# A change to a kernel

A Trainium2 kernel in raw Bass. Each change is traced through the code before it is run; then its result is given, and at the end why.

## The inputs

From the reference program:

~~~python
D_MODEL = 1024
BATCH = 1
SEQ = 256
DEPTH = 2
N_A = DEPTH // 2
N_B = DEPTH - N_A
GLA_HEADS = 4
GLA_QK = D_MODEL // 2
GLA_V = D_MODEL
GLA_HEAD_K = GLA_QK // GLA_HEADS
GLA_HEAD_V = GLA_V // GLA_HEADS
GATE_RANK = 16
GATE_TAU = 16.0
GLA_CHUNK = 64
GLA_IN = 2 * GLA_QK + 2 * GLA_V + GATE_RANK
SB_HEADS = 16
SB_HEAD_DIM = D_MODEL // SB_HEADS
BLOCK_Q = 128
D_FF = 4 * D_MODEL
DEEPNORM_ALPHA = (2.0 * DEPTH) ** 0.25
DEEPNORM_BETA = (8.0 * DEPTH) ** -0.25
LN_EPS = 1e-5
RMS_EPS = 1e-6
HEAD_DIM = 64
N_FOX_HEADS = D_MODEL // (2 * HEAD_DIM)
N_RET_HEADS = D_MODEL // (2 * HEAD_DIM)
FOX_WIDTH = N_FOX_HEADS * HEAD_DIM
RET_WIDTH = N_RET_HEADS * HEAD_DIM
MIX_WIDTH = FOX_WIDTH + RET_WIDTH
D_FF_2 = -(-8 * D_MODEL // (3 * 128)) * 128
CONV_WIDTH = 3
PLE_DIM = 256
Q_BLOCK = 128
RET_CHUNK = 128
ROPE_BASE = 10000.0
NORM_EPS = 1e-6
GN_EPS = 1e-5
IN_SIZES = (FOX_WIDTH, FOX_WIDTH, FOX_WIDTH, N_FOX_HEADS, RET_WIDTH, RET_WIDTH, RET_WIDTH, RET_WIDTH)
def setup_inputs(seed=0):
    out = dict(first_inputs(seed))
    for name, value in second_inputs(seed + 1).items():
        if name != "x":
            out[name + "_2"] = value
    return out
def setup_inputs(seed=0):
    import zlib
    import numpy as np
    out = dict(_drawn_inputs(seed))
    spreads = {}
    factors = {'gla_b_a': 4.48,
     'gla_norm_g': 8.0,
     'forget_bias_2': 25.52,
     'conv_b_2': 8.0,
     'ple_norm_w_2': 5.037}
    for name, (base, spread) in spreads.items():
        noise = np.random.default_rng([zlib.crc32(name.encode()), seed]).standard_normal(out[name].shape)
        drawn = base * np.exp(spread * noise) if base else spread * noise
        out[name] = __import__('jax').numpy.asarray(drawn.astype(out[name].dtype))
    for name, factor in factors.items():
        out[name] = (out[name] * factor).astype(out[name].dtype)
    return out
~~~

## The kernel

This version passes the check below. Parts that the changes do not touch are left out, as marked.

~~~python
import concourse.bass as bass
from concourse import mybir
from contextlib import ExitStack
import numpy as np
S = 256
D = 1024
NT = D // 128
FF = 4096
FF2 = 2816
DEPTH = 2
CW = 2048
N_UP = FF // 256
# ... lines 13 to 15 left out
LN_EPS, RMS_EPS = 1e-5, 1e-6
# ... lines 17 to 24 left out
C_MLP[1] = C_SB_O + 4
C_B2 = C_MLP[1] + 2 * N_UP
PER_B2 = 14 + 4 + 3 * N_FF + 1 + 4
C_IN = [C_B2 + PER_B2 * n for n in range(DEPTH)]
# ... lines 29 to 36 stand in the diff
FREE = dict(gla_in=0, mlp0=12, sb_in=12 + N_UP, mlp1=24 + N_UP, in0=24 + 2 * N_UP, in1=38 + 2 * N_UP)
ZERO = dict(ffn0=0, ffn1=1)
H_OF = {1: 0, 7: 4, 11: 6}
PV = dict(ln_g=0, ln_b=32, b_a=64, gla_g=68, attn_w=70, ffn_w=86, ple_w=102, fin_w=118, conv_w=126,
          conv_b=126 + 6 * FT)
NPV = 126 + 8 * FT
CONST = dict(ident=0, ones=128, blk=384, tri=512, neg=640, scan=768, mask=1024, cos=1408, sin=1664, eps=1920, fold=1922)
NCONST = 1930
def build_program(nc, xT, xtok, lnp, wstream, wa1, wa2, wf, fbias, pT, params, consts, decay, fin, out):
# ... lines 46 to 48 left out
    with ctx:
        def sb(name, shape, dt=f32):
            return ctx.enter_context(nc.sbuf_tensor(name, shape, dt))
        def sem(name):
            return ctx.enter_context(nc.semaphore(name))
        raw = sb("raw", [128, RAW, CW])
        whi = sb("whi", [128, SPLIT, CW], f32r)
        wlo = sb("wlo", [128, SPLIT, CW], f32r)
# ... lines 57 to 60 left out
        sq = sb("sq", [128, NT, S])
# ... lines 62 to 65 left out
        hhi = sb("hhi", [128, 3, 2, S], f32r)
        hlo = sb("hlo", [128, 3, 2, S], f32r)
# ... lines 68 to 75 left out
        r_col = sb("r_col", [128, 2])
        ln_st = sb("ln_st", [128, 2, 5])
# ... lines 78 to 86 left out
        ones = const("ones", 128)
# ... lines 88 to 96 left out
        yf, sqf, qf, kf, gf, hf = (flat(t) for t in (y, sq, qT, kT, gT, hT))
# ... lines 98 to 101 left out
        fin_gain = misc[:, 0:1024]
# ... lines 103 to 108 left out
        acc = ctx.enter_context(nc.psum_tensor("acc", [128, NT, S], f32))
        ring = ctx.enter_context(nc.psum_tensor("ring", [128, 4, 512], f32))
        def bank(i):
            return ring[:, i, :]
        def acc_bank(i):
            return acc[:, 2 * i:2 * i + 2, :].rearrange("p t s -> p (t s)")
# ... lines 115 to 117 left out
        hi_made, lo_made = sem("hi_made"), sem("lo_made")
        chunk_used = sem("chunk_used")
# ... lines 120 to 127 left out
        out_made, out_in = sem("out_made"), sem("out_in")
        acc_zero, acc_done, out_done = sem("acc_zero"), sem("acc_done"), sem("out_done")
        xh_made, x_made, h_made = sem("xh_made"), sem("x_made"), sem("h_made")
        y_made, mean_done, yc_made = sem("y_made"), sem("mean_done"), sem("yc_made")
        sq_made, var_done, rs_made = (sem(n) for n in ("sq_made", "var_done", "rs_made"))
        up_half, half_cross, half_sum, half_sq, half_hid = (sem("last_" + n) for n in ("up", "cross", "sum", "sq", "hi"))
# ... lines 134 to 137 left out
        p_hi, p_lo, sig_made = sem("p_hi"), sem("p_lo"), sem("sig_made")
        wf_made, r_col_done, r_col_copied = sem("wf_made"), sem("r_col_done"), sem("r_col_copied")
        silu_made, sq_summed = sem("silu_made"), sem("sq_summed")
        z_scaled, gelu_scaled = sem("z_scaled"), sem("gelu_scaled")
# ... lines 142 to 149 stand in the diff
        dve_own, act_own, pool_own = sem("dve_own"), sem("act_own"), sem("pool_own")
        (a1_done, a1_copied, gate_done, g_ln, g_cum, g_exp, g_kend, g_dec, g_attd, g_attc, g_attm, g_ktd, g_ktc,
         g_ud, g_st, g_od, g_sq, g_var, g_rs) = (sem("gla_" + n) for n in (
             "a1_done", "a1_copied", "gate_done", "ln", "cum", "exp", "kend", "dec", "attd", "attc", "attm",
             "ktd", "ktc", "ud", "st", "od", "sq", "var", "rs"))
# ... lines 155 to 162 left out
        r_swap, r_rdy, r_s, r_m, r_o, r_vs, r_vc, r_sq, r_var, r_rs = (
            sem("ret_" + n) for n in ("swap", "rdy", "s", "m", "o", "vs", "vc", "sq", "var", "rs"))
        def tok(t, half):
            return slice(t * D + half * 512, t * D + half * 512 + 512)
        def ln_bank(n, t, half):
            return acc_bank(2 * t + half) if n % 2 else bank(2 * t + half)
# ... lines 169 to 197 left out
            def sync(self, ins):
                self.need(self.mark(ins))
        block = ctx.enter_context(nc.Block())
        @block.sync
        def _(sp):
# ... lines 203 to 208 left out
            with sp.Fori(1, N_CHUNKS // RAW) as m:
                for j in range(RAW):
                    sp.wait_ge(lo_made, m * RAW + (j + 1 - RAW))
                    sp.dma_start(raw[:, j, :], wstream[m * RAW + j]).then_inc(raw_in[j], 16)
# ... lines 213 to 219 stand in the diff
        def cross_half(b):
            return ring[:, b:b + 2, 256:512]
        def main_half(b):
            return ring[:, b:b + 2, 0:256]
        def split_hi(act, c, m=0, per=RAW):
            if c >= N_CHUNKS:
                return
            act.wait_ge(raw_in[c % RAW], m * (16 * per // RAW) + 16 * (c // RAW + 1))
            if c >= SPLIT:
                act.wait_ge(chunk_used, m * per + (c - SPLIT + 1))
            act.copy(whi[:, c % SPLIT, :], raw[:, c % RAW, :]).then_inc(hi_made, 1)
        def split_lo(dve, c, m=0, per=RAW):
            if c >= N_CHUNKS:
                return
            dve.wait_ge(hi_made, m * per + (c + 1))
            if c >= SPLIT:
                dve.wait_ge(chunk_used, m * per + (c - SPLIT + 1))
            dve.tensor_tensor(wlo[:, c % SPLIT, :], raw[:, c % RAW, :], whi[:, c % SPLIT, :].bitcast(f32),
                              ALU.subtract).then_inc(lo_made, 1)
        @block.tensor
        def _(pe):
            def three(o, l1, l2, r1, r2, start, stop, **kw):
                pe.matmul(o, l1, r1, start=start, stop=False, **kw)
                pe.matmul(o, l1, r2, start=False, stop=False, **kw)
                return pe.matmul(o, l2, r1, start=False, stop=stop, **kw)
            def gemm(c, b, x_need=None, m=0, between=None):
                pe.wait_ge(lo_made, m * RAW + (c + 1))
                wh, wl = whi[:, c % SPLIT, :], wlo[:, c % SPLIT, :]
# ... lines 248 to 265 left out
            def rows_wide(c, b, second, ts=(0, 1), X=None, before_second_bank=None):
                wh, wl = whi[:, c % SPLIT, :], wlo[:, c % SPLIT, :]
                by_parts = c == C_SB_IN + 1
                pe.wait_ge(*((second_lo, 1) if by_parts else (lo_made, c + 1)))
                for t in ts:
                    at = slice(t * 128, t * 128 + 128)
# ... lines 272 to 276 left out
                    for i in range(4):
                        if by_parts and t == 0 and i == 2:
                            pe.wait_ge(lo_made, c + 1)
# ... lines 280 to 288 left out
            def second_gemm():
                for kk in range(NT):
                    if kk % 4 == 0:
                        pe.wait_ge(*((lo_made, 2) if kk else (half_lo, 1)))
# ... lines 293 to 297 left out
            def first_gemm():
# ... lines 299 to 301 left out
                for q in range(4):
                    pe.wait_ge(*((piece_lo, q + 1) if q < 3 else (lo_made, 1)))
# ... lines 304 to 310 left out
            def wide_gemm(c, b, x_need=None, mc=0, between=None, by_halves=False):
                pe.wait_ge(lo_made, mc + (c + 1))
                wh, wl = whi[:, c % SPLIT, :], wlo[:, c % SPLIT, :]
# ... lines 314 to 338 left out
            def wide_half(c, X, t):
                at = slice(t * 128, t * 128 + 128)
                if t == 0:
                    pe.wait_ge(lo_made, c + 1)
                wh, wl = whi[:, c % SPLIT, :], wlo[:, c % SPLIT, :]
# ... lines 344 to 356 left out
            def query_half(t, ks):
                c, X, at = C_IN[0], 6, slice(t * 128, t * 128 + 128)
                if t == 0 and ks[0] == 0:
                    pe.wait_ge(lo_made, c + 1)
                wh, wl = whi[:, c % SPLIT, :], wlo[:, c % SPLIT, :]
# ... lines 362 to 374 left out
            def rows_half(n, c, t, half, l1, l2, first, last, ks=range(2)):
                o, wh, wl = ln_bank(n, t, half), whi[:, c % SPLIT, :], wlo[:, c % SPLIT, :]
                for k in range(2):
                    w = slice(k * D + half * 512, k * D + half * 512 + 512)
                    at = slice(t * 128, t * 128 + 128)
                    pe.matmul(o, l1[:, k, at], wh[:, w], start=first and k == 0, stop=False, skip_group_check=True)
                    pe.matmul(o, l1[:, k, at], wl[:, w], start=False, stop=False, skip_group_check=True)
                    mm = pe.matmul(o, l2[:, k, at], wh[:, w], start=False, stop=last and k == 1, skip_group_check=True)
                return mm
# ... lines 384 to 386 left out
            def turn(n, t, src):
                for half in range(2):
                    in_two = t == 1 and half == 0
                    pe.wait_ge(*((first_h, n + 1) if in_two else (ln_h, 4 * n + 2 * t + half + 1)))
                    for f in range(4):
# ... lines 392 to 394 left out
                        at = t * D + half * 512 + f * 128
# ... lines 396 to 584 left out
            def turned_keys():
# ... lines 586 to 591 left out
                for t in range(2):
                    tok = slice(t * 128, t * 128 + 128)
# ... lines 594 to 697 left out
            def out_rows(j, t):
                if t == 0:
                    pe.wait_ge(lo_made, C_SB_O + j + 1)
# ... lines 701 to 730 left out
            for L in range(DEPTH):
                X = 6 + 4 * L
                def forget_logits():
                    if L == 0:
                        pe.wait_ge(wf_made, 1)
                    pe.wait_ge(y_made, 4 * 3 * L + 4)
# ... lines 737 to 741 left out
                def scale_column():
                    pe.wait_ge(rs_made, 3 * L + 1)
# ... lines 744 to 777 left out
                def fox_values(p):
# ... lines 779 to 781 left out
                    value_pair(p, p * 128, sqf[:, 768:1152], sqf[:, 1152:1536]).then_inc(f_o, 2)
# ... lines 783 to 801 left out
                for i in range(RET_H // 2 + 1):
# ... lines 803 to 814 left out
                    if i >= 1:
# ... lines 816 to 819 left out
                        W0, W1 = (sqf[:, (g % 4) * 384:(g % 4) * 384 + 384] for g in (h, h + 1))
                        value_pair(4 + i - 1, 512 + h * 64, W0, W1).then_inc(r_o, 2)
                def variances():
                    for e in range(2):
                        pe.wait_ge(r_sq, 2 * L + e + 1)
                        pe.wait_ge(x_made, 4 * (X + 1) + e + 1)
                        pe.matmul(acc_bank(e), blk, yf[:, 1024 + e * 512:1536 + e * 512], start=True,
# ... lines 827 to 831 left out
                for j in range(4):
                    if j == 3:
                        pe.wait_ge(rs_made, 3 * L + 3)
                    gemm(C_GATE[L] + j, j, X + 3 if j == 0 else None)
# ... lines 836 to 857 stand in the diff
                    for t in range(2):
                        for f in range(4):
                            mm = pe.transpose(acc_bank(2 * t + half)[:, f * 128:f * 128 + 128],
                                              hT[:, 4 * half + f, t * 128:t * 128 + 128], ident)
# ... lines 862 to 887 stand in the diff
            for q in range(4):
                act.dma_start(pair(hT, q), xT[:, 2 * q:2 * q + 2, :]).then_inc(x_in[q], 16)
            def x_high(X, src, waits):
                for j in range(4):
# ... lines 892 to 895 left out
            def squares(n, src, made, base, last=False):
                for j in range(4):
                    act.wait_ge(made, base + j + 1)
                    if last and j == 3:
                        for t in (6, 7):
                            act.activation(sq[:, t, :], src[:, t, :], ACT.Square).then_inc(sq_made, 1)
                    else:
                        act.activation(pair(sq, j), pair(src, j), ACT.Square).then_inc(sq_made, 1)
            def power(r, psum, scale, eps):
                own.sync(act.activation(r, psum, ACT.Ln, bias=eps_col[eps], scale=scale))
                return act.activation(r, r, ACT.Exp, scale=-0.5)
            def inverse_root(n, psum, eps):
                act.wait_ge(var_done, n + 1)
                power(rs1, psum, 1 / D, eps).then_inc(rs_made, 1)
            def layer_norm(n, X, last=False):
                def scale(t):
                    act.wait_ge(ln_mean, 2 * n + t + 1)
                    st = ln_st[:, t, :]
                    own.sync(act.activation(gf[:, 0:1024], yf[:, t * D:t * D + D], ACT.Square, bias=st[:, 2:3],
                                            accum_out=st[:, 3:4]))
# ... lines 916 to 942 left out
                def ahead_high(part):
                    c = (C_GLA_O + 3, C_MLP[0] + 2 * N_UP - 1, C_SB_O + 3, C_MLP[1] + 2 * N_UP - 1)[n] + AHEAD
                    if part == 0:
                        act.wait_ge(raw_in[c % RAW], 16 * (c // RAW + 1))
                        act.wait_ge(chunk_used, c - SPLIT + 1)
# ... lines 948 to 962 left out
                if last:
# ... lines 964 to 967 left out
                    act.copy(hT[:, 2:4, 128:256], four(second_part(n))[:, 2:4, :]).then_inc(y_made, 2)
                    keep(1, 1).then_inc(y_made, 2)
            def load_gb(n):
                act.dma_start(gains(n), lnp[n]).then_inc(gb_in, 16)
            def weighted_high(n, w, i0, j):
                act.wait_ge(y_made, 4 * n + j + 1)
# ... lines 974 to 978 left out
            def evacuate(c, n, dest, between, first_row, rows_done):
                for j in range(n):
                    split_hi(act, c + j + AHEAD)
                    row = j - first_row
                    if row in (1, 3):
                        b = j % 4 - 1
                        act.wait_ge(v_half, rows_done + row // 2 + 1)
                        act.copy(v_rows(0, row // 2), bank(b)).then_inc(gemm_free, 1)
                        act.wait_ge(chunk_used, c + j + 1)
                        act.copy(v_rows(1, row // 2), bank(b + 1)).then_inc(gemm_free, 1)
                    elif row not in (0, 2):
                        act.wait_ge(chunk_used, c + j + 1)
                        d, func, scale = dest(j)
                        act.activation(d, two(bank(j % 4)), func, scale=scale).then_inc(gemm_free, 1)
# ... lines 993 to 999 left out
            def mlp(n):
# ... lines 1001 to 1004 left out
                def high(i, m=0):
                    s = i % 3
                    act.wait_ge(hid_sq, m * 6 + (h0 + i + 1))
                    act.copy(hhi[:, s, :, :], pair(qT, s)).then_inc(hid_hi, 1)
# ... lines 1009 to 1028 left out
                def last_high(t):
                    act.wait_ge(*((hid_sq, h0 + i + 1) if t else (half_sq, n + 1)))
                    act.copy(hhi[:, s, t, :], qT[:, 2 * s + t, :]).then_inc(hid_hi if t else half_hid, 1)
# ... lines 1032 to 1037 left out
                act.wait_ge(chunk_used, c - SPLIT + 1)
                act.copy(whi[:, c % SPLIT, half(0)], raw[:, c % RAW, half(0)]).then_inc(first_half_hi, 1)
                act.copy(whi[:, c % SPLIT, half(1)], raw[:, c % RAW, half(1)]).then_inc(hi_made, 1)
            def ffn(L):
# ... lines 1042 to 1047 left out
                def a_crossed(c, i, m=0):
                    act.wait_ge(chunk_used, m * RAW + (c + 1))
                    act.copy(two(yf[:, 0:512]), cross_half(0)).then_inc(a_cross, 1)
                def g_crossed(c, i, m=0):
                    act.wait_ge(chunk_used, m * RAW + (c + 1))
                    act.copy(two(yf[:, 512:1024]), cross_half(2)).then_inc(g_cross, 1)
# ... lines 1054 to 1126 left out
            def inverse_root_of_o(h):
                act.wait_ge(g_var, h + 1)
                power(rs[:, h * 256:h * 256 + 256], bank(2 + h % 2)[:, 0:256], 1 / 256, RMS_EPS).then_inc(g_rs, 1)
# ... lines 1130 to 1181 left out
            for p in range(6):
# ... lines 1183 to 1188 left out
                act.activation(d, two(bank(p % 2)), func, scale=scale).then_inc(gemm_free, 1)
# ... lines 1190 to 1208 left out
            for L in range(DEPTH):
                X = 6 + 4 * L
# ... lines 1211 to 1225 left out
                def p_high():
                    act.wait_ge(p_in, 16 * (L + 1))
                    act.copy(hhi[:, 2, :, :], two(gf[:, 1024:1536])).then_inc(p_hi, 1)
# ... lines 1229 to 1231 left out
                act.copy(r_col[:, :], acc[:, 4, 0:2]).then_inc(r_col_copied, 1)
# ... lines 1233 to 1240 left out
                def v_evacuate(j, part):
                    act.wait_ge(r_col_copied, L + 1)
                    act.wait_ge(gemm_free, FREE[f"in{L}"] + j - 1)
                    for t in range(2):
# ... lines 1245 to 1248 left out
                        act.activation(v_rows(t, part), bank(t), ACT.Copy, scale=r_col[:, t:t + 1]).then_inc(gemm_free, 1)
                for j in range(4, 14):
# ... lines 1251 to 1254 left out
                    if i < FOX_H and i % 2 == 0:
                        for h in (i, i + 1):
# ... lines 1257 to 1259 left out
                            act.activation(P[:, 128:384], P[:, 128:384], ACT.Exp, bias=st[:, 3:4],
                                           accum_out=st[:, 5:6]).then_inc(f_e, 1)
                    elif i < FOX_H:
                        for h in (i - 1, i):
# ... lines 1264 to 1266 left out
                            act.copy(sqf[:, 768 + (h % 2) * 384:1152 + (h % 2) * 384],
                                     bank(2 + h % 2)[:, 0:384]).then_inc(f_tc, 1)
# ... lines 1269 to 1280 left out
                for j in range(2):
                    act.wait_ge(r_o, RET_H * L + 4 * j + 4)
                    act.activation(pair(y, 2 + j), pair(acc, 2 + j), ACT.Square).then_inc(r_sq, 1)
                for j in range(2):
                    act.wait_ge(r_var, 2 * L + j + 1)
                    power(rs[:, j * 512:j * 512 + 512], acc_bank(j), 1 / 64, GN_EPS).then_inc(r_rs, 1)
                split_hi(act, C_OUT[L] + 1 + AHEAD)
# ... lines 1288 to 1290 left out
                for j in (2, 3):
                    split_hi(act, C_OUT[L] + j + AHEAD)
                for j in range(4):
                    weighted_high(3 * L + 1, "ffn_w", 8 * L, j)
# ... lines 1295 to 1301 stand in the diff
                load_exp_ln()
                if L + 1 == DEPTH:
                    break
                split_hi(act, C_GATE[L] + AHEAD)
                squares_of_h(3 * L + 2)
                split_hi(act, C_GATE[L] + 1 + AHEAD)
                inverse_root(3 * L + 2, bank(3)[:, 0:S], RMS_EPS)
                for j in range(4):
                    if 1 <= j < 3:
                        split_hi(act, C_GATE[L] + j + 1 + AHEAD)
                    act.wait_ge(z_scaled, 4 * L + j + 1)
                    z = kf[:, j * 512:j * 512 + 512]
                    act.activation(z, z, ACT.Sigmoid).then_inc(sig_made, 1)
                if L + 1 < DEPTH:
                    act.wait_ge(chunk_used, C_GATE[L] + 4)
                    for j in range(4):
                        weighted_high(3 * L + 3, "attn_w", 8 * L + 8, j)
                        if j == 1:
                            split_hi(act, C_GATE[L] + 4 + AHEAD)
                load_exp_ln()
            def gate_made(t, half):
                act.activation(kf[:, tok(t, half)], bank(2 * half + t), ACT.Sigmoid,
                               scale=r_col[:, t:t + 1]).then_inc(sig_made, 1)
            def token_sum(t, half):
                act.wait_ge(y_made, 4 * 6 + 2 * half + t + 1)
                return act.activation(sqf[:, tok(t, half)], qf[:, tok(t, half)], ACT.Square,
                                      accum_out=ln_st[:, t, half:half + 1])
            def token_root(t):
# ... lines 1330 to 1344 stand in the diff
                gate_made(t, 0)
            split_hi(act, C_END[3])
            for t in range(2):
                token_sum(t, 0).then_inc(end_sum, 1)
# ... lines 1349 to 1363 stand in the diff
            own = Own(dve, dve_own)
            def low_columns(c, a, b):
                return dve.tensor_tensor(wlo[:, c % SPLIT, a:b], raw[:, c % RAW, a:b], whi[:, c % SPLIT, a:b].bitcast(f32),
                                         ALU.subtract)
# ... lines 1368 to 1374 left out
            def layer_norm(n, X, last=False):
                dest = yf if last else hf
                def residual(t, half):
# ... lines 1378 to 1381 left out
                    return own.mark(dve.scalar_tensor_tensor(yf[:, tok(t, half)], hf[:, tok(t, half)], ALPHA,
                                                             ln_bank(n, t, half), ALU.mult, ALU.add,
                                                             accum_out=ln_st[:, t, half:half + 1]))
                def centre(t):
                    st = ln_st[:, t, :]
                    dve.tensor_scalar(st[:, 2:3], st[:, 0:1], st[:, 1:2], -1 / D, ALU.add, ALU.mult).then_inc(ln_mean, 1)
# ... lines 1388 to 1391 left out
                def normed(t, half, centred):
# ... lines 1393 to 1395 left out
                    at = half * 512
                    if t == 1 and half == 0:
                        dve.scalar_tensor_tensor(dest[:, D:D + 256], hf[:, D:D + 256], ln_st[:, 1, 4:5],
                                                 gains(n)[:, D:D + 256], ALU.mult, ALU.add).then_inc(first_h, 1)
                        at = 256
                    to = slice(t * D + at, t * D + half * 512 + 512)
                    dve.scalar_tensor_tensor(dest[:, to], hf[:, to], ln_st[:, t, 4:5],
                                             gains(n)[:, D + at:D + half * 512 + 512], ALU.mult,
                                             ALU.add).then_inc(ln_h, 1)
# ... lines 1405 to 1436 left out
                dve.wait_ge(gb_in, 16 * (n + 1))
# ... lines 1438 to 1444 left out
                if n % 2:
                    low_columns(ahead, 1536, 2048).then_inc(lo_made, 1)
# ... lines 1447 to 1471 left out
            def sum_squares(n):
# ... lines 1473 to 1475 left out
                dve.tensor_tensor(sq[:, 0, :], sq[:, 0, :], sq[:, 1, :], ALU.add).then_inc(sq_summed, 1)
            def mlp(n):
                c0, free, h0 = C_MLP[n], FREE[f"mlp{n}"], N_UP * n
                def hidden(i, m=0):
                    s = i % 3
                    dve.wait_ge(hid_cross, m * 6 + (h0 + i + 1))
                    dve.tensor_tensor(pair(kT, s), main_half(2 * (i % 2)), pair(qT, s), ALU.add).then_inc(gemm_free, 1)
# ... lines 1483 to 1504 left out
                def last_sum(t):
                    dve.wait_ge(*((hid_cross, h0 + i + 1) if t else (half_cross, n + 1)))
                    dve.tensor_tensor(kT[:, 2 * s + t, :], main_half(2 * (i % 2))[:, t, :], qT[:, 2 * s + t, :],
                                      ALU.add).then_inc(gemm_free if t else half_sum, 1)
# ... lines 1509 to 1527 left out
                dve.wait_ge(chunk_used, c - SPLIT + 1)
# ... lines 1529 to 1539 left out
            def ffn(L):
# ... lines 1541 to 1543 left out
                def a_part(c, i, m=0):
                    s = i % 2
                    at, half = yf[:, 1024:1536], yf[:, 0:512]
# ... lines 1547 to 1551 left out
                def conv(i, m=0):
                    s = i % 2
                    dve.wait_ge(a_copied, m * 2 + (b + i + 1))
                    for step in range(3):
                        for t in range(2):
                            o = kf[:, s * 512 + t * 256:s * 512 + t * 256 + 256]
                            at = s * 516 + t * 258 + 2 - step
# ... lines 1559 to 1672 left out
            for n in range(3):
                dve.wait_ge(g_ud, max(n + 1, 2))
                for h in range(GLA_H):
                    u = acc_bank(2 * (n % 2) + h // 2)[:, (h % 2) * 256:(h % 2) * 256 + 256]
                    at = n * 1024 + h * 256
# ... lines 1678 to 1763 left out
            def add_to_h(j, psum):
                dve.tensor_tensor(pair(hT, j), pair(hT, j), psum, ALU.add).then_inc(y_made, 1)
            for L in range(DEPTH):
                X = 6 + 4 * L
                sum_squares(3 * L)
                if L == 0:
                    dve.wait_ge(q_cross, 1)
                    dve.tensor_tensor(pair(qT, 0), acc_main(), pair(kT, 3), ALU.add).then_inc(q_sum, 1)
# ... lines 1772 to 1775 left out
                dve.wait_ge(rs_made, 3 * L + 1)
# ... lines 1777 to 1790 left out
                own.sync(dve.tensor_tensor_scan(cum[:, 2, :], cst[0:FOX_H, CONST["ones"]:CONST["ones"] + S], cum[:, 1, :],
                                                0.0, ALU.mult, ALU.add))
# ... lines 1793 to 1805 left out
                def centre_values():
                    dve.wait_ge(gemm_free, FREE[f"in{L}"] + 12)
                    by_head = v[:, :, 512:1024].rearrange("p t (h d) -> p t h d", d=64)
                    dve.tensor_reduce(v_sum[:, :, :], by_head, mybir.AxisListType.X, ALU.add).then_inc(r_vs, 1)
# ... lines 1810 to 1814 left out
                def rotary(n):
# ... lines 1816 to 1819 left out
                    dve.tensor_tensor(t, t, turned, ALU.add).then_inc(r_rdy, 1)
# ... lines 1821 to 1896 left out
                for j in range(4):
                    if j < 2:
                        split_lo(dve, C_GATE[L] + j + 1 + AHEAD)
                    if j == 0:
                        dve.wait_ge(rs_made, 3 * L + 3)
                    dve.wait_ge(chunk_used, C_GATE[L] + j + 1)
                    dve.tensor_tensor(pair(kT, j), two(bank(j)), wide(rs1, 2), ALU.mult).then_inc(z_scaled, 1)
                    if j == 2:
                        split_lo(dve, C_GATE[L] + 3 + AHEAD)
                for j in range(4):
                    dve.wait_ge(*((proj_done, 3 * L + j + 1) if j < 3 else (chunk_used, C_PROJ[L] + 1)))
                    dve.wait_ge(sig_made, 4 * L + j + 1)
                    own.sync(dve.tensor_tensor(pair(kT, j), pair(kT, j), pair(acc, j), ALU.mult))
                    add_to_h(j, pair(kT, j))
                    if j and L + 1 < DEPTH:
                        weighted_low(X + 4, "attn_w", 8 * L + 8, [j - 1])
                if L + 1 < DEPTH:
# ... lines 1914 to 1940 stand in the diff
            for t in range(2):
                pool.wait_ge(g_attc, t + 1)
                a = sqf[:, 1024 + t * 512:1536 + t * 512]
                own.sync(pool.affine_select(out=a, in_=a, compare_op=ALU.is_ge, fill=0.0, base=0,
# ... lines 1945 to 1954 left out
            for p in range(SB_H // 2 + 1):
                if p < SB_H // 2:
                    for h in (2 * p, 2 * p + 1):
                        pool.wait_ge(s_sp, h + 1)
                        own.sync(strict(yf[:, (h % 4) * 384:(h % 4) * 384 + 384]))
                        if h >= 4:
                            pool.wait_ge(s_lw, h - 3)
                        pool.tensor_copy(sp_part(hhi, h), yf[:, (h % 4) * 384:(h % 4) * 384 + 384]).then_inc(s_hi, 1)
                if p:
                    for g in (2 * p - 2, 2 * p - 1):
                        pool.wait_ge(s_w, g + 1)
                        strict(sqf[:, (g % 4) * 384:(g % 4) * 384 + 384]).then_inc(s_wm, 1)
            for L in range(DEPTH):
                pool.wait_ge(chunk_used, C_GATE[0] + 1 if L else C_IN[0] + 1)
                own.mark(pool.memset(pick.bitcast(f32), 0.0))
                own.sync(pool.memset(cum_hl.bitcast(f32), 0.0))
                for a in (0, 32, 64, 96):
                    r = slice(a, a + FOX_H)
# ... lines 1973 to 1978 stand in the diff
    n = w.shape[1] // 256
    return w.reshape(NT, 128, n, 256).transpose(2, 1, 0, 3).reshape(n, 128, CW)
def _wide_cols(w):
    n = w.shape[1] // 512
    return w.reshape(2, 4, 128, n, 512).transpose(3, 0, 2, 1, 4).reshape(2 * n, 128, CW)
def _rows(w):
    n = w.shape[0] // 256
    return w.reshape(n, 2, 128, D).transpose(0, 2, 1, 3).reshape(n, 128, CW)
def _stream(i):
    w = i["gla_w_in"][0]
    parts = [_cols(w[:, 0:1024]), _wide_cols(w[:, 1024:2048]), _cols(w[:, 2048:3072]), _rows(i["gla_w_o"][0])]
    def mlp(n):
        up, down = _cols(i["mlp_w_up"][n]), _rows(i["mlp_w_down"][n])
        parts.append(up[0:1])
        for s in range(1, N_UP):
            parts.extend([up[s:s + 1], down[s - 1:s]])
        parts.append(down[N_UP - 1:])
    mlp(0)
    kw, vw = i["kv_w"][:, 0:D], i["kv_w"][:, D:]
    by_turns = np.stack([_cols(kw), _cols(i["sb_w_q"][0])], axis=1).reshape(8, 128, CW)
    parts.extend([_wide_cols(vw), by_turns, _rows(i["sb_w_o"][0])])
    mlp(1)
    for n in range(DEPTH):
        w = i["w_in_2"][n]
        fq, fk, fv, rq, rk, rv, rg = (w[:, a:a + 512] for a in (0, 512, 1024, 1544, 2056, 2568, 3080))
        parts.extend((_wide_cols if p is fv or p is rv else _cols)(p) for p in (fq, fk, fv, rq, rk, rv, rg))
        parts.append(_rows(i["w_out_2"][n]))
        up, down = i["w_up_2"][n], _rows(i["w_down_2"][n])
        a, g = _cols(up[:, :FF2]), _cols(up[:, FF2:])
        parts.extend([a[0:1], g[0:1]])
        for s in range(1, N_FF):
            parts.extend([a[s:s + 1], g[s:s + 1], down[s - 1:s]])
        parts.append(down[N_FF - 1:])
        gate, proj = i["w_ple_gate_2"][n], _rows(i["w_ple_proj_2"][n])
        if n + 1 < DEPTH:
# ... lines 2014 to 2020 stand in the diff
        return np.asarray(a).reshape(-1, 128).T
    return np.ascontiguousarray(np.concatenate([
        c(i["ln_g"]), c(i["ln_b"]), c(i["gla_b_a"]), c(i["gla_norm_g"]), c(i["attn_norm_w_2"]), c(i["ffn_norm_w_2"]),
# ... lines 2024 to 2026 left out
def _gains(i):
    gb = np.stack([i["ln_g"].reshape(4, D), i["ln_b"].reshape(4, D)], axis=1).reshape(4, 1, 2 * D)
    return np.ascontiguousarray(np.broadcast_to(gb, (4, 128, 2 * D)))
def _constants():
# ... lines 2031 to 2035 left out
    scan = np.where(np.arange(S) % 64 == 0, 0.0, 1.0)[None, :] * np.ones((128, 1))
    parts = dict(ident=p == f, ones=np.ones((128, 256)), blk=p // 64 == f // 64, tri=-(p >= f).astype(float),
                 neg=-np.ones((128, 128)), scan=scan,
                 mask=np.concatenate([causal, np.zeros((128, 128)), causal], axis=1), cos=np.cos(ang), sin=np.where(d < 32, -1.0, 1.0) * np.sin(ang),
                 eps=np.tile([LN_EPS, RMS_EPS], (128, 1)), fold=p % 32 == np.arange(FOX_H)[None, :])
# ... lines 2041 to 2048 left out
def kernel(**inputs):
# ... lines 2050 to 2052 left out
    arrays = dict(
# ... lines 2054 to 2065 left out
        fin=np.ascontiguousarray(np.broadcast_to(i["final_norm_w_2"].reshape(1, D), (128, D))),
# ... lines 2067 to 2073 left out
~~~

## The check

Each version is built for the chip and then run in the instruction-level simulator with its race detector on. The run must end, and the outputs must be finite and agree with the reference within bounds. A version can fail by a data race, a semaphore race, a deadlock, NaN or inf, wrong values, a read of memory that it has not written, or a refusal by the build. The simulator fills memory that was never written with NaN and refuses most reads of bytes that still belong to an earlier tile.

## Change 1, to the kernel above

~~~diff
--- before.py
+++ after.py
@@ -29,8 +29,8 @@
 C_OUT = [c + 14 for c in C_IN]
 C_FFN = [c + 18 for c in C_IN]
 C_GATE = [c + 3 * N_FF for c in C_FFN]
-C_PROJ = [C_GATE[0] + 4, C_GATE[1] + 2]
-C_END = [C_GATE[1] + j for j in (0, 1, 3, 4)]
+C_PROJ = [C_GATE[0] + 4, C_GATE[1] + 3]
+C_END = [C_GATE[1] + j for j in (0, 1, 2, 4)]
 N_CHUNKS = C_B2 + PER_B2 * DEPTH
 RAW, SPLIT = 6, 3
 AHEAD = 2
@@ -142,8 +142,8 @@
         pick_made = sem("pick_made")
         proj_done = sem("proj_done")
         xt_in, gb_in = sem("xt_in"), sem("gb_in")
-        fin_in, h_turned, h_kept, end_half = (sem(n) for n in ("fin_in", "h_turned", "h_kept", "end_half"))
-        end_sum, end_bias, end_rs, out_scaled = (sem(n) for n in ("end_sum", "end_bias", "end_rs", "out_scaled"))
+        h_turned, h_kept, end_half, end_pooled = (sem(n) for n in ("h_turned", "h_kept", "end_half", "end_pooled"))
+        end_sum, end_stat, end_rs, out_scaled = (sem(n) for n in ("end_sum", "end_stat", "end_rs", "out_scaled"))
         first_h, first_T, first_hi, first_lo = (sem("first_" + n) for n in ("h", "T", "hi", "lo"))
         q_cross, q_sum = sem("q_cross"), sem("q_sum")
         ln_acc, ln_mean, ln_rs, ln_h, ln_T = (sem("ln_" + n) for n in ("acc", "mean", "rs", "h", "T"))
@@ -213,7 +213,7 @@
             for c in range(N_CHUNKS // RAW * RAW, N_CHUNKS):
                 sp.wait_ge(lo_made, c + 1 - RAW)
                 sp.dma_start(raw[:, c % RAW, :], wstream[c]).then_inc(raw_in[c % RAW], 16)
-            for made, n, t, e in ((out_made, 2, 0, 0), (out_made, 3, 0, 1), (out_scaled, 1, 1, 0), (out_made, 4, 1, 1)):
+            for made, n, t, e in ((out_made, 1, 0, 0), (end_pooled, 1, 0, 1), (out_scaled, 1, 1, 0), (out_made, 2, 1, 1)):
                 sp.wait_ge(made, n)
                 sp.dma_start(out[:, t, e * 512:e * 512 + 512], yf[:, tok(t, e)]).then_inc(out_in, 16)
             sp.wait_ge(out_in, 4 * 16)
@@ -836,22 +836,22 @@
                     if j == 1:
                         squares_sum(3 * L + 2, bank(3)[:, 0:S])
                 ple_projection(C_PROJ[L], L)
-            def gate_rows(j, between=None):
+            def gate_rows(j, ts=(0, 1), between=None):
                 c, second = C_END[j], j % 2
                 pe.wait_ge(lo_made, c + 1)
                 wh, wl = whi[:, c % SPLIT, :], wlo[:, c % SPLIT, :]
-                for i, t in ([(i, t) for i in range(4) for t in range(2)] if j < 2 else
-                             [(i, t) for t in range(2) for i in range(4)]):
+                for i, t in ([(i, t) for i in range(4) for t in ts] if j < 2 else [(i, t) for t in ts for i in range(4)]):
                     kk, at, w = 4 * second + i, slice(t * 128, t * 128 + 128), slice(i * 512, i * 512 + 512)
                     if j < 2 and i % 2 == 0 and t == 0:
                         pe.wait_ge(x_made, 4 * 13 + kk // 2 + 1)
-                    if between is not None and (i, t) == (2, 0):
+                    if between is not None and (i, t) == (3, 0):
                         between()
                     mm = three(bank(j - second + t), xhi[:, kk, at], xlo[:, kk, at], wh[:, w], wl[:, w], kk == 0,
                                kk == NT - 1, skip_group_check=True)
-                    if j == 3 and (i, t) == (3, 0):
-                        mm.then_inc(end_half, 1)
-                mm.then_inc(chunk_used, 1)
+                if 1 in ts:
+                    mm.then_inc(chunk_used, 1)
+                else:
+                    mm.then_inc(end_half, 1)
             def turned_h():
                 pe.wait_ge(y_made, 4 * 6)
                 for half in range(2):
@@ -862,26 +862,36 @@
                         mm.then_inc(h_turned, 1)
             def token_squares():
                 pe.wait_ge(sq_summed, 6)
+                pe.wait_ge(h_kept, 4)
                 for t in range(2):
-                    mm = pe.matmul(bank(3)[:, t:t + 1], sq[:, 0, t * 128:t * 128 + 128], ones[:, 0:1], start=t == 0,
+                    mm = pe.matmul(acc_bank(3)[:, t:t + 1], sq[:, 0, t * 128:t * 128 + 128], ones[:, 0:1], start=t == 0,
                                    stop=True, skip_group_check=True)
                 mm.then_inc(var_done, 1)
-            def projected_rows():
-                c = C_PROJ[1]
-                pe.wait_ge(lo_made, c + 1)
+            def projected_rows(t, half):
+                pe.wait_ge(lo_made, C_PROJ[1] + 1)
                 pe.wait_ge(p_lo, 2)
-                for half in range(2):
-                    for t in range(2):
-                        pe.wait_ge(h_kept, 2 * half + t + 1)
-                        mm = rows_half(1, c, t, half, hhi[:, 2, :, :], hlo[:, 2, :, :], True, True)
-                        mm.then_inc(*((chunk_used if half and t else proj_done), 1))
+                rows_half(1, C_PROJ[1], t, half, hhi[:, 2, :, :], hlo[:, 2, :, :], True, True).then_inc(proj_done, 1)
+            def last_projected():
+                pe.wait_ge(rs_made, 6)
+                pe.wait_ge(sig_made, 4 + 1)
+                wh, wl = whi[:, C_PROJ[1] % SPLIT, :], wlo[:, C_PROJ[1] % SPLIT, :]
+                for q in range(2):
+                    o = (bank(0) if q else acc_bank(3))[:, 0:256]
+                    for k in range(2):
+                        w = slice(k * D + 512 + q * 256, k * D + 768 + q * 256)
+                        mm = three(o, hhi[:, 2, k, 128:256], hlo[:, 2, k, 128:256], wh[:, w], wl[:, w], k == 0, k == 1,
+                                   skip_group_check=True)
+                    mm.then_inc(*((chunk_used if q else proj_done), 1))
             gate_rows(0)
             turned_h()
-            gate_rows(1, token_squares)
-            projected_rows()
-            pe.wait_ge(rs_made, 6)
+            gate_rows(1, between=token_squares)
             gate_rows(2)
-            gate_rows(3)
+            projected_rows(0, 0)
+            projected_rows(1, 0)
+            gate_rows(3, (0,))
+            projected_rows(0, 1)
+            gate_rows(3, (1,))
+            last_projected()
         @block.scalar
         def _(act):
             own = Own(act, act_own)
@@ -1295,7 +1305,7 @@
                 squares_of_h(3 * L + 1)
                 if L + 1 == DEPTH:
                     act.wait_ge(r_m, RET_H * DEPTH)
-                    act.dma_start(fin_gain, fin).then_inc(fin_in, 16)
+                    act.dma_start(fin_gain, fin).then_inc(gb_in, 16)
                 ffn(L)
                 for j in range(4):
                     weighted_high(3 * L + 2, "ple_w", 8 * L, j)
@@ -1330,15 +1340,15 @@
                 r = ln_st[:, t, 4:5]
                 own.sync(act.activation(r, ln_st[:, t, 1:2], ACT.Ln, bias=ln_st[:, t, 2:3], scale=1 / D))
                 act.activation(r, r, ACT.Exp, scale=-0.5).then_inc(end_rs, 1)
-            split_hi(act, C_PROJ[1])
+            split_hi(act, C_END[2])
             squares_of_h(5)
             for e in range(2):
                 for t in range(2):
                     act.wait_ge(h_turned, 2 * e + t + 1)
                     act.copy(qf[:, tok(t, e)], acc_bank(2 * t + e)).then_inc(h_kept, 1)
-            split_hi(act, C_END[2])
+            split_hi(act, C_PROJ[1])
             act.wait_ge(var_done, 6)
-            power(r_col[:, :], bank(3)[:, 0:2], 1 / D, RMS_EPS).then_inc(rs_made, 1)
+            power(r_col[:, :], acc_bank(3)[:, 0:2], 1 / D, RMS_EPS).then_inc(rs_made, 1)
             act.wait_ge(rs_made, 6)
             act.wait_ge(chunk_used, C_END[1] + 1)
             for t in range(2):
@@ -1349,15 +1359,18 @@
             act.wait_ge(end_half, 1)
             gate_made(0, 1)
             own.sync(token_sum(0, 1))
-            act.wait_ge(chunk_used, C_END[3] + 1)
+            act.wait_ge(chunk_used, C_PROJ[1] + 1)
             gate_made(1, 1)
             load_exp_ln()
-            act.wait_ge(end_bias, 1)
+            act.wait_ge(end_stat, 2)
             token_root(0)
-            own.sync(token_sum(1, 1))
+            act.wait_ge(y_made, 4 * 6 + 4)
+            own.sync(act.activation(sqf[:, D + 512:D + 768], qf[:, D + 512:D + 768], ACT.Square,
+                                    accum_out=ln_st[:, 1, 1:2]))
+            act.wait_ge(end_stat, 3)
             token_root(1)
             act.wait_ge(end_rs, 2)
-            act.wait_ge(out_made, 1)
+            act.wait_ge(end_stat, 1)
             act.activation(yf[:, tok(1, 0)], kf[:, tok(1, 0)], ACT.Copy, scale=ln_st[:, 1, 4:5]).then_inc(out_scaled, 1)
         @block.vector
         def _(dve):
@@ -1914,27 +1927,42 @@
                     weighted_low(X + 4, "attn_w", 8 * L + 8, [3])
                 split_lo(dve, C_GATE[L] + 4 + AHEAD)
             def gated_rows(t, half):
-                at, n = tok(t, half), 2 * half + t + 1
-                dve.wait_ge(*((proj_done, 3 + n) if n < 4 else (chunk_used, C_PROJ[1] + 1)))
-                dve.wait_ge(sig_made, 4 + n)
+                at = tok(t, half)
+                dve.wait_ge(proj_done, 3 + 2 * half + t + 1)
+                dve.wait_ge(sig_made, 4 + 2 * half + t + 1)
                 own.sync(dve.tensor_tensor(kf[:, at], kf[:, at], acc_bank(2 * t + half), ALU.mult))
                 dve.tensor_tensor(qf[:, at], qf[:, at], kf[:, at], ALU.add).then_inc(y_made, 1)
-            split_lo(dve, C_END[2])
+            def last_gated(q):
+                at = slice(D + 512 + q * 256, D + 768 + q * 256)
+                dve.wait_ge(*((chunk_used, C_END[3] + 1) if q else (proj_done, 3 + 4)))
+                dve.wait_ge(sig_made, 8)
+                own.sync(dve.tensor_tensor(kf[:, at], kf[:, at], (bank(0) if q else acc_bank(3))[:, 0:256], ALU.mult))
+                dve.tensor_tensor(qf[:, at], qf[:, at], kf[:, at], ALU.add).then_inc(y_made, 1)
+            def scaled_rows(t, half):
+                dve.scalar_tensor_tensor(yf[:, tok(t, half)], qf[:, tok(t, half)], ln_st[:, t, 4:5],
+                                         fin_gain[:, half * 512:half * 512 + 512], ALU.mult, ALU.mult).then_inc(out_made, 1)
+            split_lo(dve, C_PROJ[1])
             for t in range(2):
                 gated_rows(t, 0)
             split_lo(dve, C_END[3])
-            dve.wait_ge(fin_in, 16)
+            dve.wait_ge(gb_in, 5 * 16)
             dve.wait_ge(y_made, 4 * 6 + 2)
-            dve.tensor_tensor(kf[:, tok(1, 0)], qf[:, tok(1, 0)], fin_gain[:, 0:512], ALU.mult).then_inc(out_made, 1)
+            dve.tensor_tensor(kf[:, tok(1, 0)], qf[:, tok(1, 0)], fin_gain[:, 0:512], ALU.mult).then_inc(end_stat, 1)
             dve.wait_ge(end_sum, 2)
-            dve.tensor_scalar(ln_st[:, :, 2:3], ln_st[:, :, 0:1], 1 / D, RMS_EPS, ALU.mult, ALU.add).then_inc(end_bias, 1)
-            for t in range(2):
-                gated_rows(t, 1)
-            dve.wait_ge(y_made, 4 * 6 + 4)
-            for t, e in ((0, 0), (0, 1), (1, 1)):
-                dve.wait_ge(end_rs, t + 1)
-                dve.scalar_tensor_tensor(yf[:, tok(t, e)], qf[:, tok(t, e)], ln_st[:, t, 4:5],
-                                         fin_gain[:, e * 512:e * 512 + 512], ALU.mult, ALU.mult).then_inc(out_made, 1)
+            dve.tensor_scalar(ln_st[:, :, 2:3], ln_st[:, :, 0:1], 1 / D, RMS_EPS, ALU.mult, ALU.add).then_inc(end_stat, 1)
+            gated_rows(0, 1)
+            last_gated(0)
+            last_gated(1)
+            dve.wait_ge(y_made, 4 * 6 + 5)
+            dve.wait_ge(end_stat, 2)
+            own.sync(dve.scalar_tensor_tensor(sqf[:, D + 768:2 * D], qf[:, D + 768:2 * D], 1.0, qf[:, D + 768:2 * D],
+                                              ALU.mult, ALU.mult, accum_out=ln_st[:, 1, 3:4]))
+            dve.scalar_tensor_tensor(ln_st[:, 1, 2:3], ln_st[:, 1, 3:4], 1 / D, ln_st[:, 1, 2:3], ALU.mult,
+                                     ALU.add).then_inc(end_stat, 1)
+            dve.wait_ge(end_rs, 1)
+            scaled_rows(0, 0)
+            dve.wait_ge(end_rs, 2)
+            scaled_rows(1, 1)
         @block.gpsimd
         def _(pool):
             own = Own(pool, pool_own)
@@ -1973,6 +2001,11 @@
                     ins = pool.tensor_copy(pick[r, :, :], ident[r, r].unsqueeze(2).to_broadcast([FOX_H, FOX_H, 128]))
                     if a == 96:
                         ins.then_inc(pick_made, 1)
+            pool.wait_ge(gb_in, 5 * 16)
+            pool.wait_ge(y_made, 4 * 6 + 3)
+            own.sync(pool.tensor_tensor(kf[:, tok(0, 1)], qf[:, tok(0, 1)], fin_gain[:, 512:1024], ALU.mult))
+            pool.wait_ge(end_rs, 1)
+            pool.tensor_scalar(yf[:, tok(0, 1)], kf[:, tok(0, 1)], ln_st[:, 0, 4:5], None, ALU.mult).then_inc(end_pooled, 1)
 def _tiles(a, n=None):
     return np.ascontiguousarray(a.reshape(-1, 128, a.shape[-1]).transpose(1, 0, 2))
 def _cols(w):
@@ -2014,7 +2047,7 @@
             parts.extend([_cols(gate), proj])
         else:
             gate = _wide_cols(gate)
-            parts.extend([gate[0:2], proj, gate[2:4]])
+            parts.extend([gate[0:3], proj, gate[3:4]])
     return np.concatenate(parts, axis=0)
 def _params(i):
     def c(a):
~~~

### Trace

1. Hunks, in order.
- Constants: with g = C_GATE[1], C_PROJ[1] moves from g+2 to g+3 and C_END[2] from g+3 to g+2.
- Semaphores: `fin_in` and `end_bias` leave; `end_pooled` and `end_stat` arrive.
- Output DMAs on sp: new waits on `out_made`, `end_pooled`.
- PE: `gate_rows` takes `ts`; `token_squares` moves from ring bank 3 to acc bank 3; the projection is split; `last_projected` uses acc bank 3 and ring bank 0.
- `fin` DMA now increments `gb_in`.
- Scalar tail: chunk order of splits, r_col source, waits, a 256-column square.
- Vector tail: `last_gated`, a square sum, `scaled_rows`.
- Pool tail: two new instructions on kf, yf. Host: `gate[0:3], proj, gate[3:4]`.

2. Does the stream match the constants? `_wide_cols` gives gate chunks ordered column block first, then the two K halves. Thus g, g+1 serve block 0; g+2 = gate[2], g+3 = proj, g+4 = gate[3]. `C_END` = g, g+1, g+2, g+4. They agree, and N_CHUNKS stays g+5.

3. Are the splits still in chunk order? Scalar issues `split_hi(act, C_END[2])` (g+2), `split_hi(act, C_PROJ[1])` (g+3), `split_hi(act, C_END[3])` (g+4). Their waits on `chunk_used` are g, g+1, g+2. Vector's printed ones are g+3 and g+4, the same indices as before. The low part of g+2 is split in lines left out, whose spelling is not visible. Slots mod 3: g+4 reuses g+1's slot, waited by count g+2. Chunk g+3 keeps its own slot until the end, as no later chunk exists.

4. `chunk_used` on PE: gate_rows(0) gives g+1, gate_rows(1) g+2, gate_rows(2) g+3. `gate_rows(3, (0,))` increments only `end_half`; `gate_rows(3, (1,))` gives g+4; `last_projected` q=1 gives g+5. Scalar's wait before `gate_made(1, 1)` is `C_PROJ[1] + 1` = g+4, reached after bank 3's last matmul. Vector's `C_END[3] + 1` = g+5 is the second projection quarter. The names look crossed, but the counts are right. Could one be met early? The increments come from PE matmuls, which the Trainium skill's tensor engine page says complete in program order.

5. `proj_done` enters the tail at 3 (layer 0 uses three). (0,0) gives 4, (1,0) 5, (0,1) 6, `last_projected` q=0 gives 7. `gated_rows` waits 3+2*half+t+1: 4, 5, 6; `last_gated(0)` waits 7. `sig_made` is 5, 6, 7, 8 in the order of `gate_made`. `y_made` becomes 25, 26, 27, 28, 29. Readers wait 25, 26, 27 in `token_sum`, 27 on Pool, 28 on Scalar for columns 512:768, 26 and 29 on Vector. Each matches.

6. PSUM, first half. `pe.wait_ge(rs_made, 6)` before gate_rows(2) is gone. Does gate_rows(2) overwrite bank 3 while Scalar reads the variances? `power(r_col[:, :], acc_bank(3)[:, 0:2], ...)` now reads acc, and gate_rows(2) writes ring banks 2 and 3, so no shared bank. `token_squares` writes acc bank 3, which held turned h (t=1, half=1); `pe.wait_ge(h_kept, 4)` orders it after Scalar's copies. The first matmul starts the bank; the second finds its bits clear and overwrites column 1.

7. PSUM, second half. projected_rows write acc 0, 2, 1, all evacuated by that same h_kept wait. `last_projected` writes acc bank 3 after `rs_made` 6 (r_col read done) and ring bank 0 after `sig_made` 5, that is gate_made(0,0), bank 0's only reader. Scalar reads bank 2 after `end_half` while PE writes acc 1 and ring bank 3, and bank 3 after g+4 while PE writes acc 3 and bank 0. Vector reads acc 3 after 7 while PE is on bank 0. No two engines meet in one bank. By the Trainium skill's PSUM page start bits belong to a bank and quadrant; each open group (bank 2, bank 3) has its own bank, so the interleaved projections clear nothing of theirs.

8. Operands of the quarters: weights at k*1024+512+q*256, 256 wide; stationary `hhi[:, 2, k, 128:256]`, token half 1. Output columns 512+q*256 agree with `slice(D + 512 + q * 256, D + 768 + q * 256)`.

9. Can the engines wait in a ring? PE reaches token_squares needing h_kept 4, which needs h_turned, issued earlier by PE. Scalar's g+3 split needs g+1, already issued. gate_rows(3) needs lo_made g+5; Vector splits it after gated (0,0), (1,0), which need proj_done 4 and 5, issued before gate_rows(3). Scalar's `token_sum(0, 1)` needs y_made 27, from Vector after sig 7 and proj 6, both earlier. `last_projected` needs only sig 5. Chain closes.

10. Statistics. Vector's `tensor_scalar` writes column 2 for both t after `end_sum` 2, end_stat 2. Scalar's token_root(0) reads after 2. For t=1 Vector sums columns 768:1024 into column 3 with own.sync, then adds sum/D into column 2, preceded by `dve.wait_ge(end_stat, 2)`; end_stat 3. Scalar puts columns 512:768 into column 1 with own.sync, then waits 3. The bias is half0/D + eps + quarter/D, the input quarter/D: the full mean square. Junk outputs sqf D+512:D+768 and D+768:2D are disjoint. Does accum_out with op1 = mult sum? The printed residual uses op1 = add, so it does not distinguish; the Trainium skill does not say. An additive accumulator is the plain reading.

11. Pool: kf tok(0,1) is last read by Vector's add carrying y_made 27; Pool overwrites after it, syncs, waits `end_rs` 1, and writes yf. All operands are SBUF, legal for Pool. fin_gain: `gb_in` has four gains loads, so 5*16 is the fifth; Vector's norm 3 awaited 64, and Scalar issues `fin` later, behind `r_m`, so the fifth's increments cannot fill an earlier wait.

12. Outputs: out_made 1 is (0,0), 2 is (1,1), end_pooled (0,1), out_scaled (1,0). The last reads kf tok(1,0) after end_stat 1, implied by 3. Vector waits y_made 29 before `scaled_rows` reads its own qf writes.

13. Nothing found fails. The riskiest new access is PE reusing ring bank 0 and acc bank 3 in `last_projected`, closed by `pe.wait_ge(rs_made, 6)` and `pe.wait_ge(sig_made, 4 + 1)`. The residual doubts are the accumulator's reduction and unseen split lines. The forecast is a pass.

Verdict before the run: it passes the check (chance of passing: 83 in 100).

### Result

The version passed the check. It also gave the right result on a Trainium2 chip.

## Why change 1 passed

A near version failed with a data race:

~~~text
PsumBankConflict: PSUM bank conflict (core 0): DVE READ(acc) and the earlier PE WRITE(acc) both use PSUM bank 3, partitions 0-31, and nothing orders them: the earlier instruction is PE instruction #7938 and engine DVE is only synchronized with PE instructions through #7932.
Prior Instruction I-6266 :  PE Matmult out=[dt.float32@acc_set+1792:[[2048, 128], [1, 256]]] in=[dt.float32r@whi_set+5888:[[6144, 128], [1, 256]], dt.float32r@hlo_set+1408:[[1536, 128], [1, 128]]] start_tensor_calc=False stop_tensor_calc=True tile_size=(128, 128) tile_position=(0, 0)  update:S[chunk_used]++1
[cut]
~~~

From that version to this one:

~~~diff
--- before.py
+++ after.py
@@ -874,7 +874,8 @@
             def last_projected():
                 pe.wait_ge(rs_made, 6)
+                pe.wait_ge(sig_made, 4 + 1)
                 wh, wl = whi[:, C_PROJ[1] % SPLIT, :], wlo[:, C_PROJ[1] % SPLIT, :]
                 for q in range(2):
-                    o = acc_bank(3)[:, q * 256:q * 256 + 256]
+                    o = (bank(0) if q else acc_bank(3))[:, 0:256]
                     for k in range(2):
                         w = slice(k * D + 512 + q * 256, k * D + 768 + q * 256)
@@ -1936,5 +1937,5 @@
                 dve.wait_ge(*((chunk_used, C_END[3] + 1) if q else (proj_done, 3 + 4)))
                 dve.wait_ge(sig_made, 8)
-                own.sync(dve.tensor_tensor(kf[:, at], kf[:, at], acc_bank(3)[:, q * 256:q * 256 + 256], ALU.mult))
+                own.sync(dve.tensor_tensor(kf[:, at], kf[:, at], (bank(0) if q else acc_bank(3))[:, 0:256], ALU.mult))
                 dve.tensor_tensor(qf[:, at], qf[:, at], kf[:, at], ALU.add).then_inc(y_made, 1)
             def scaled_rows(t, half):
~~~

The place most easily broken is PSUM: the last projection is computed in two quarters so that Vector can consume the first while PE computes the second.

In the near version both quarters used `acc_bank(3)[:, q * 256:q * 256 + 256]`. Vector's read of quarter 0 waits, as far as PE's projection goes, only for `proj_done` 7, which the last matmul of quarter 0 raises; its other wait, `sig_made` 8, covers no later matmul. The blamed write, `acc_set+1792`, is 1536 + 256: the second half of acc bank 3, where quarter 1 was written, and it updates `chunk_used`. Vector is synchronized through PE #7932 and the write is #7938, six matmuls later: two values of `k` times three, exactly quarter 1. The columns are disjoint, but the message's rule goes by bank. The PSUM page agrees: a TensorE write and a VectorE access to one bank and quadrant collide even at different columns.

Here `o = (bank(0) if q else acc_bank(3))[:, 0:256]` puts quarter 1 in another bank, and `last_gated` reads the same place after `chunk_used` reaches `C_END[3] + 1`. Ring bank 0 still held the gate logits that `gate_made(0, 0)` reads, so `pe.wait_ge(sig_made, 4 + 1)` orders the reuse. `pe.wait_ge(rs_made, 6)` does the same for the statistics in acc bank 3. Dropping either wait: not run.

The trace in hindsight. The forecast was right. Step 7 decided it: Vector on acc 3 while PE is on bank 0, with both reuses closed by waits.

Step 9 is false in "`last_projected` needs only sig 5": the code also has `pe.wait_ge(rs_made, 6)`. The chain still closes, since Scalar itself waits `rs_made` 6 before its first `gate_made`.

Step 3 is also false in "as no later chunk exists": chunk g+4 is later, as step 2 says. Chunk g+3 keeps its slot because g+4 takes g+1's slot, and the next chunk for g+3's slot would be g+6, which does not exist.

Step 3 (low part of chunk g+2) and step 11 (four gains loads, what `r_m` orders) rested partly on left-out lines; the simulator's pass settles both there. Step 10 left open whether `accum_out` sums when the second operation is a multiply; correct values in the simulator and on the chip settle that it does here.

To carry over. When one PSUM result is split so that another engine reads the first part while PE computes the second, check that the parts lie in different banks (or at least different quadrants), not merely different columns, and that the borrowed bank's pending reader is waited for.
